# A change to a kernel

A Trainium2 kernel in raw Bass. Each change is traced through the code before it is run; then its result is given, and at the end why.

## The inputs

From the reference program:

~~~python
D_MODEL = 1024
BATCH = 1
SEQ = 1024
DEPTH = 2
DEC_BATCH = 8
DEC_SEQ = 8
PAST_LEN = 1024
PAGE_SIZE = 128
N_MIXERS = 2
N_A = (DEPTH + 1) // 2
N_B = DEPTH // 2
RW_HEAD = 64
RW_HEADS = D_MODEL // RW_HEAD
RW_DECAY_LORA = 64
RW_AAA_LORA = 64
RW_GATE_LORA = 160
RW_GN_EPS = 64e-5
ATT_GROUPS = ((128, 1), (512, 4), (2048, 16))
N_GROUPS = 3
ATT_HEADS = 8
ATT_HEAD_DIM = 64
ATT_WIDTH = ATT_HEADS * ATT_HEAD_DIM
ATT_SCALE = ATT_HEAD_DIM ** -0.5
ROT_DIM = ATT_HEAD_DIM // 4
ROPE_THETA = 500000.0
D_FF = 2816
CONV_W = 3
NORM_EPS = 1e-6
F32 = jnp.float32
kernel_name = 'hybrid_rwkv7_dilated_swa_convffn_step'
_drawn_inputs = setup_inputs
def setup_inputs(seed: int = 0) -> dict:
    key = jax.random.key(seed)
    ks = iter(jax.random.split(key, 64))
    nrm = lambda shape, scale=1.0: jax.random.normal(next(ks), shape, F32) * scale
    D = D_MODEL
    H, N = RW_HEADS, RW_HEAD
    F2 = 2 * D_FF
    wl = [min(w, PAST_LEN) for (w, _) in ATT_GROUPS]
    kvshape = lambda L: (N_B, DEC_BATCH, L, 2, ATT_HEADS, ATT_HEAD_DIM)
    return {
        'x_prompt': nrm((BATCH, SEQ, D)),
        'x_sample': nrm((DEC_BATCH, DEC_SEQ, D)),
        'state_shift': nrm((N_A, DEC_BATCH, D)),
        'state_wkv': nrm((N_A, DEC_BATCH, H, N, N), 0.3),
        'cache_kv_w128': nrm(kvshape(wl[0])),
        'cache_kv_w512': nrm(kvshape(wl[1])),
        'cache_kv_w2048': nrm(kvshape(wl[2])),
        'state_conv': nrm((DEPTH, DEC_BATCH, CONV_W - 1, F2)),
        'norm_g': 1.0 + nrm((DEPTH, 4, D), 0.05),
        'rw_mu': jax.random.uniform(next(ks), (N_A, 6, D), F32),
        'rw_wr': nrm((N_A, D, D), D ** -0.5),
        'rw_wk': nrm((N_A, D, D), D ** -0.5),
        'rw_wv': nrm((N_A, D, D), D ** -0.5),
        'rw_wo': nrm((N_A, D, D), D ** -0.5),
        'rw_w0': nrm((N_A, D), 0.5),
        'rw_w1': nrm((N_A, D, RW_DECAY_LORA), D ** -0.5),
        'rw_w2': nrm((N_A, RW_DECAY_LORA, D), 0.3 * RW_DECAY_LORA ** -0.5),
        'rw_a0': nrm((N_A, D), 0.5),
        'rw_a1': nrm((N_A, D, RW_AAA_LORA), D ** -0.5),
        'rw_a2': nrm((N_A, RW_AAA_LORA, D), 0.3 * RW_AAA_LORA ** -0.5),
        'rw_g1': nrm((N_A, D, RW_GATE_LORA), D ** -0.5),
        'rw_g2': nrm((N_A, RW_GATE_LORA, D), RW_GATE_LORA ** -0.5),
        'rw_kk': 0.85 + nrm((N_A, D), 0.05),
        'rw_ka': 1.0 + nrm((N_A, D), 0.05),
        'rw_rk': nrm((N_A, H, N), 0.1),
        'rw_lnx_g': 1.0 + nrm((N_A, D), 0.05),
        'rw_lnx_b': nrm((N_A, D), 0.02),
        'at_wqkv': nrm((N_B, D, 3 * N_GROUPS * ATT_WIDTH), D ** -0.5),
        'at_wo': nrm((N_B, ATT_WIDTH, D), ATT_WIDTH ** -0.5),
        'ff_wup': nrm((DEPTH, D, F2), D ** -0.5),
        'ff_conv_w': nrm((DEPTH, CONV_W, F2), CONV_W ** -0.5),
        'ff_conv_b': nrm((DEPTH, F2), 0.02),
        'ff_wdown': nrm((DEPTH, D_FF, D), D_FF ** -0.5),
    }
def setup_inputs(seed=0):
    import zlib
    import numpy as np
    out = dict(_drawn_inputs(seed))
    spreads = {}
    factors = {}
    for name, (base, spread) in spreads.items():
        noise = np.random.default_rng([zlib.crc32(name.encode()), seed]).standard_normal(out[name].shape)
        drawn = base * np.exp(spread * noise) if base else spread * noise
        out[name] = __import__('jax').numpy.asarray(drawn.astype(out[name].dtype))
    for name, factor in factors.items():
        out[name] = (out[name] * factor).astype(out[name].dtype)
    return out
~~~

## The kernel

This version passes the check below. Parts that the changes do not touch are left out, as marked.

~~~python
from contextlib import ExitStack
import numpy as np
import concourse.bass as bass
from concourse import mybir
F32 = mybir.dt.float32
ACT = mybir.ActivationFunctionType
ALU = mybir.AluOpType
AX = mybir.AxisListType
D, SEQ, NB, NS = 1024, 1024, 8, 8
P = 128
KT = D // P
T = SEQ + NB * NS
DFF = 2816
FT = DFF // P
PAIRS, HD, C = D // 128, 64, 64
NCH = T // C
GROUPS3 = ((128, 1), (512, 4), (2048, 16))
AP_ = 4
# ... lines 19 to 22 left out
TB = [(0, 384), (384, 384), (768, 320)]
class Machine:
    def __init__(self, nc, ctx):
# ... lines 26 to 31 left out
        self.tmp = sb("tmp", 5216)
        self.ng = sb("gains", 2 * 4 * KT)
        self.ident = sb("ident", P)
        self.ones = sb("ones", P)
        self.eps = sb("eps", 2)
        self.small = sb("small", 24)
        self.ps = ctx.enter_context(nc.psum_tensor("ps", [P, 8, 512], F32))
        self.norm_sems = [ctx.enter_context(nc.semaphore(f"norm_{n}")) for n in (
# ... lines 40 to 63 left out
    squared, summed, rooted, inverted, scaled = m.norm_sems
# ... lines 65 to 98 left out
def tail(m, a, layer, src, kt, weights, mixed, reload=None):
# ... lines 100 to 109 left out
    at = {u: n + 1 for n, u in enumerate(ups)}
    with ExitStack() as ctx:
        sem = lambda n: ctx.enter_context(nc.semaphore(f"t{layer}_{n}"))
# ... lines 113 to 115 left out
        vin = [sem(f"vec{s}") for s in range(2)]
# ... lines 117 to 123 left out
        stat, rooted, inverted, spread, applied = (sem(n) for n in ("stat", "rooted", "inverted", "spread", "applied"))
# ... lines 125 to 139 left out
        SQ, ACC, TMP = zip(buffers(m.big, 17 * T), buffers(m.tmp, 0))
# ... lines 141 to 356 left out
        def _(dve):
# ... lines 358 to 412 left out
            for f in range(FT):
# ... lines 414 to 418 left out
                for q, dst in enumerate((gate, cval)):
# ... lines 420 to 429 left out
                    for j in (1, 2):
                        for out, tap in parts:
                            dve.drain()
                            ins = dve.scalar_tensor_tensor(out=out, in0=tap(j), scalar=cw(j), in1=out, op0=ALU.mult, op1=ALU.add)
# ... lines 434 to 452 left out
def rwkv_inputs(m, a, scratch):
# ... lines 454 to 457 left out
    with ExitStack() as ctx:
        sem = lambda n: ctx.enter_context(nc.semaphore(f"in_{n}"))
# ... lines 460 to 465 left out
        lora = tiles(m.big, 16 * T, 3, T)
# ... lines 467 to 470 left out
        prev = tiles(m.tmp, KT * L1 + 48, KT, NB)
# ... lines 472 to 500 left out
        def _(dve):
# ... lines 502 to 504 left out
            for k in range(KT):
# ... lines 506 to 508 left out
                ins = dve.tensor_tensor(xs[:, :, 0], prev[:, k, :], hs[:, :, 0], ALU.subtract)
# ... lines 510 to 518 left out
        def _(pe):
            u = 0
            for j, cols in enumerate(((0, 64), (64, 128), (128, 256), (256, 288))):
                src = (0, 1, 0, 0)[j]
                lo = 64 if j == 1 else 0
# ... lines 524 to 548 left out
        def _(act):
            for j, (tile, lo, rows, func) in enumerate(((0, 0, 64, ACT.Tanh), (0, 64, 64, ACT.Copy),
                                                        (1, 0, 128, ACT.Sigmoid), (2, 0, 32, ACT.Sigmoid))):
                for b, (t0, n) in enumerate(TB):
                    act.wait_ge(product, 3 * j + b + 1)
                    act.activation(lora[lo:lo + rows, tile, t0:t0 + n], m.ps[lo:lo + rows, 3 * (j % 2) + b, 0:n],
                                   func).then_inc(copied, 1)
            with act.Fori(0, NU // 2) as i:
                for s in range(2):
                    for b, (t0, n) in enumerate(TB):
                        act.wait_ge(product, i * 6 + (12 + 3 * s + b + 1))
                        act.activation(stage[:, s, t0:t0 + n], m.ps[:, 3 * s + b, 0:n], ACT.Copy).then_inc(copied, 1)
def rwkv_core(m, a, scratch):
    nc = m.nc
    G3 = [(0, 6), (6, 12), (12, NCH)]
# ... lines 564 to 570 stand in the diff
                                                  (i, "x2"), (i, "y2")]
# ... lines 572 to 592 stand in the diff
    def numbered(first, before, after, end):
        order = list(first)
        for i in range(PAIRS):
# ... lines 596 to 598 left out
    SUMS = numbered([(0, "levels"), (0, "keys")], ["vars"], ([], ["keys"], ["W", "U"]), [(LAST, "vars")])
    ACTS = numbered([(0, "squares"), (0, "roots"), (0, "powers")], ["deviations", "deviation_roots"],
                    (["queries"], ["squares", "roots", "powers"], ["U"]), [(LAST, "deviations"), (LAST, "deviation_roots")])
    with ExitStack() as ctx:
        sem = lambda n: ctx.enter_context(nc.semaphore(f"rw_{n}"))
        ld_r = [sem(f"load_r{n}") for n in range(2)]
        consts, zeroed, ld_k, ld_v, ld_w, ld_g, ld_s, out_s = (
            sem(n) for n in ("consts", "zeroed", "load_k", "load_v", "load_lora", "load_gate", "load_state",
                             "state_out"))
        full, outd, outa, yfull, ytaken, am = (
            sem(n) for n in ("psum_full", "dve_out", "act_out", "y_full", "y_out", "level_mask"))
# ... lines 610 to 615 left out
        V, G, Kk, SG, A, LS, EP, EI, B, K = (row(m.big, n) for n in (0, 1, 2, 3, 4, 5, 6, 7, 8, 9))
        YT, SQ = row(m.big, 10), row(m.big, 11)
# ... lines 618 to 622 left out
        lora = tiles(m.big, 16 * T, 3, T)
        um, vm = (SQ[:, n * NB * HD:(n + 1) * NB * HD].rearrange("p (b v) -> p b v", b=NB) for n in range(2))
        offs = {"tmp": 0}
        def small(w):
            o = offs["tmp"]
            offs["tmp"] += w
            assert offs["tmp"] <= 5216
            return m.tmp[:, o:o + w]
# ... lines 631 to 637 left out
        lw = small(2 * P).rearrange("p (n j) -> p n j", n=2)
        lg = small(2 * P).rearrange("p (n j) -> p n j", n=2)
# ... lines 640 to 646 left out
        PW0, PA0, PKK, PKA, PRK, PLG, PLB = range(7)
        col = lambda i, j: pv[:, i, j:j + 1]
        bc = lambda ap, n: ap.unsqueeze(1).broadcast_to([ap.shape[0], n, ap.shape[1]])
        halves = ((0, 64), (64, 128))
        heads = (slice(0, 64), slice(64, 128))
        EVENTS = ("q0", "diff", "rkr", "inv", "ready")
        def prepared(i, event):
            return 5 * i + EVENTS.index(event) + 1
        def bank(i, st, g, c0=0, c1=None):
            n = G3[g][1] - G3[g][0] if c1 is None else c1
# ... lines 657 to 662 stand in the diff
            who, before = TAKEN[i, st]
            eng.wait_ge({"d": outd, "a": outa, "y": ytaken}[who], before + g + 1)
        block = ctx.enter_context(nc.Block())
        @block.sync
        def _(sp):
            def fetch(dst, n, signal):
                sp.dma_start(dst, scratch[n]).then_inc(signal, 16)
            sp.dma_start(lw, a["lw2"][0, :, 0:2, :]).then_inc(ld_w, 16)
            sp.dma_start(pv, a["pv"].rearrange("i p n -> p i n")).then_inc(consts, 16)
            fetch(Kk, PAIRS, ld_k)
# ... lines 673 to 675 left out
            for lo, hi in halves:
                sp.dma_start(lm[lo:hi], a["c_level"][lo:hi, :, lo:hi]).then_inc(consts, 16)
            fetch(Rt[0], 0, ld_r[0])
# ... lines 679 to 685 stand in the diff
                    sp.wait_ge(prep_d, prepared(i, "ready"))
                    fetch(Kk, PAIRS + i + 1, ld_k)
                    if i:
# ... lines 689 to 695 stand in the diff
                sp.dma_start(lg, a["lw2"][i, :, 2:4, :]).then_inc(ld_g, 16)
                if i:
                    sp.wait_ge(std, (i - 1) * 17 + 17)
                    sp.dma_start(a["o_state"][i - 1], sout).then_inc(out_s, 16)
                    sp.dma_start(sbc, a["s0c"][i]).then_inc(ld_s, 16)
                if i < LAST:
                    wait_full(sp, i, "vt", 2)
                    fetch(V, 2 * PAIRS + i + 1, ld_v)
            sp.wait_ge(std, LAST * 17 + 17)
            sp.dma_start(a["o_state"][LAST], sout).then_inc(out_s, 16)
            sp.wait_ge(out_s, 16 * PAIRS)
        @block.gpsimd
        def _(pool):
            pool.memset(qm, 0.0).then_inc(zeroed, 1)
            pool.wait_ge(consts, 9 * 16)
            for i in range(PAIRS):
                for g, (c0, c1) in enumerate(G3):
                    wait_taken(pool, i, "at", g)
                    pool.tensor_tensor(AMc[:, c0:c1, :], ATc[:, c0:c1, :], bc(lm[:, 0, :], c1 - c0), ALU.mult).then_inc(am, 1)
                pool.wait_ge(acts, ACTS[i, "U"])
                pool.tensor_tensor(um, bc(Us, NB), rowb.unsqueeze(2).broadcast_to([P, NB, HD]), ALU.mult)
                pool.tensor_tensor(vm, bc(VTc[:, SC, :], NB), rowb.unsqueeze(2).broadcast_to([P, NB, HD]),
# ... lines 718 to 728 stand in the diff
            def roots(j):
                act.wait_ge(small_ps, SUMS[j, "keys"])
                act.activation(rootk, m.ps[:, 6, 0:18], ACT.Sqrt).then_inc(acts, 1)
            def powers(j):
                act.wait_ge(prep_d, prepared(j, "diff"))
                act.activation(EP, LS, ACT.Exp, scale=-DEC)
                act.activation(SG, SG, ACT.Exp, scale=-DEC)
            def inverse_powers(j):
                wait_full(act, j, "bonus", 2)
                act.activation(EI, LS, ACT.Exp, scale=DEC)
                act.drain()
                act.activation(pend[j % 2][:, 0:PC], EP[:, C - 1:SEQ:C], ACT.Copy)
                act.activation(pend[j % 2][:, PC:PC + NB], EP[:, SEQ + NS - 1:T:NS], ACT.Copy).then_inc(acts, 1)
            def out(i, st, dst, scale=1.0):
                for g, (c0, c1) in enumerate(G3):
                    wait_full(act, i, st, g)
                    act.activation(dst[:, c0:c1, :], bank(i, st, g), ACT.Copy, scale=scale).then_inc(outa, 1)
            def take_y(i, g):
                t0, n = TB[g]
                act.wait_ge(yfull, 3 * i + g + 1)
                act.activation(YT[:, t0:t0 + n], flat(i, "Y", g), ACT.Copy).then_inc(ytaken, 1)
            def deviations(i):
                wait_taken(act, i, "mean", 2)
                act.activation(SQ, YT, ACT.Square).then_inc(acts, 1)
            def deviation_roots(i):
# ... lines 754 to 772 stand in the diff
                if i:
                    deviations(i - 1)
                out(i, "bt", BTc)
                if i:
                    deviation_roots(i - 1)
                out(i, "kt", KTc)
                out(i, "vt", VTc)
                act.wait_ge(prep_d, prepared(i, "ready"))
                dst = qm.rearrange("p (b x) -> p b x", x=C + NS)[:, :, 0:NS]
                act.activation(dst, Qt[i % 2][:, SEQ:T].rearrange("p (b s) -> p b s", b=NB), ACT.Copy).then_inc(acts, 1)
# ... lines 783 to 785 left out
                out(i, "bv", BVc)
# ... lines 787 to 792 left out
                out(i, "G", Gc, scale=-1.0)
                act.wait_ge(small_ps, SUMS[i, "U"])
# ... lines 795 to 810 stand in the diff
        @block.vector
        def _(dve):
            def normal_key(j):
# ... lines 814 to 825 stand in the diff
            def bonus_terms(j):
                dve.wait_ge(ld_r[j % 2], 16 * (j // 2 + 1))
                dve.drain()
                dve.scalar_tensor_tensor(out=EI, in0=Rt[j % 2], scalar=col(j, PRK), in1=Kk, op0=ALU.mult,
                                         op1=ALU.mult).then_inc(prep_d, 1)
            def inverse_norms(j):
                dve.wait_ge(acts, ACTS[j, "roots"])
                dve.tensor_scalar(invk, rootk, 1e-12, None, ALU.max)
                dve.drain()
                dve.reciprocal(invk, invk).then_inc(prep_d, 1)
            def unit_keys(j):
                for g, (t0, n) in enumerate(TB):
                    wait_full(dve, j, "kn", g)
                    dve.tensor_tensor(Qt[j % 2][:, t0:t0 + n], Qt[j % 2][:, t0:t0 + n], flat(j, "kn", g), ALU.mult).then_inc(outd, 1)
# ... lines 840 to 843 left out
                    dve.tensor_tensor(BB[j % 2][:, t0:t0 + n], V[:, t0:t0 + n], flat(j, "bonus", g), ALU.mult).then_inc(outd, 1)
# ... lines 845 to 860 left out
            def mask(i, st, which, dst):
                for g, (c0, c1) in enumerate(G3):
                    wait_full(dve, i, st, g)
                    for s0, s1, sampled in split(g):
                        ins = dve.tensor_tensor(dst[:, s0:s1, :], bank(i, st, g, s0 - c0, s1 - c0),
# ... lines 866 to 913 left out
            for i in range(PAIRS):
# ... lines 915 to 936 left out
                    dve.tensor_tensor(Xc[:, c0:c1, :], bc(two, c1 - c0), bank(i, "t0", g), ALU.subtract).then_inc(outd, 1)
# ... lines 938 to 982 left out
                for g, (c0, c1) in enumerate(G3):
# ... lines 984 to 986 left out
                    dve.tensor_tensor(r, r, bank(i, "RP", g, 0, c1 - c0), ALU.subtract).then_inc(outd, 1)
# ... lines 988 to 991 left out
                for c in range(1, PC):
                    dve.wait_ge(stp, i * 16 + c)
                    dst = Sc[:, c, :] if c < PC - 1 else sout[:, 8, :]
                    dve.scalar_tensor_tensor(out=dst, in0=m.ps[:, 6 + c % 2, 0:HD], scalar=pend[i % 2][:, c:c + 1],
                                             in1=Nc[:, c, :], op0=ALU.mult, op1=ALU.add).then_inc(std, 1)
# ... lines 997 to 999 left out
            finish(LAST)
        @block.tensor
# ... lines 1002 to 1022 stand in the diff
                    mm = pe.matmul(m.ps[:, bank_, 2 * j:2 * j + 2], src[:, t0:t0 + P], bones[:, 0:P:64], start=True, stop=True)
                mm.then_inc(small_ps, 1)
            def spread(i, st, inv):
                for g in range(3):
                    free(i, st, g)
                    for j in range(3 * g, 3 * g + 3):
                        rows = slice(0, P) if j < 8 else slice(64, P)
                        for h, r in enumerate(heads):
                            mm = pe.matmul(m.ps[r, 3 * SLOT[i, st] + g, (j - 3 * g) * P:(j - 3 * g) * P + (P if j < 8 else 64)],
                                           inv[rows, 2 * j + h:2 * j + h + 1].broadcast_to([P if j < 8 else 64, 64]),
                                           m.ident[rows, rows], start=True, stop=True)
                    mm.then_inc(full, 1)
# ... lines 1035 to 1042 left out
            def bonus(j):
# ... lines 1044 to 1056 left out
            def chunks(i, st, parts, before=None, last=NCH):
                for g, (c0, c1) in enumerate(G3):
# ... lines 1059 to 1067 left out
                    mm.then_inc(full, 1)
            def y_part(i, c, lhs, rhs, start, stop, width=(0, C)):
                g = [g for g, (c0, c1) in enumerate(G3) if c0 <= c < c1][0]
                for r in heads:
                    o = (c - G3[g][0]) * C
                    mm = pe.matmul(m.ps[r, 3 * SLOT[i, "Y"] + g, o + width[0]:o + width[1]], lhs[r], rhs[r],
                                   start=start, stop=stop, skip_group_check=True)
                return mm
            pe.wait_ge(consts, 9 * 16)
            for l in range(6):
                for r in heads:
# ... lines 1079 to 1094 stand in the diff
                pe.wait_ge(prep_d, prepared(i, "ready"))
                chunks(i, "at", [(Bc, Qch)])
                chunks(i, "kq", [(Kc, Qch)])
# ... lines 1098 to 1101 left out
                chunks(i, "bt", [(Bc, two)])
# ... lines 1103 to 1109 left out
                chunks(i, "bv", [(KQc, VTc)], lambda g: (wait_taken(pe, i, "vt", g), wait_taken(pe, i, "kq", g)))
# ... lines 1111 to 1155 left out
                for c in range(1, PC):
                    pe.wait_ge(std, i * 17 + c)
                    for r in heads:
                        mm = pe.matmul(m.ps[r, 6 + c % 2, 0:HD], Ec[r, c, :], Sc[r, c - 1, :], start=True, stop=True)
                    mm.then_inc(stp, 1)
                    if c == 1:
                        wait_taken(pe, i, "RP", 2)
# ... lines 1163 to 1174 stand in the diff
                    for r in heads:
                        mm = pe.matmul(m.ps[r, 6, :], lhs[r, SC, :], rhs[r].rearrange("p b v -> p (b v)"), start=(q == 0), stop=(q == 1))
                mm.then_inc(stp, 1)
# ... lines 1178 to 1180 left out
AO_TILE = 13
def prompt_attention(m, a, scratch):
    nc = m.nc
    SLOTS = [(i, g) for i in range(AP_) for g in range(3)]
# ... lines 1185 to 1189 left out
    TAKEN, counts = {}, {"a": 0, "d": 0}
    for s, p in PIECES:
        who = "d" if p[0] in ("rQ", "rK") else "a"
        counts[who] += 1
        TAKEN[s, p] = (who, counts[who])
    with ExitStack() as ctx:
        sem = lambda n: ctx.enter_context(nc.semaphore(f"pa_{n}"))
        consts, proj, pta, ptd, roped, kvst = (
            sem(n) for n in ("consts", "proj", "proj_act", "proj_dve", "roped", "kv_stored"))
        sfull, biased, maxed, expd, ptfull, pt, nfull, ntaken = (
            sem(n) for n in ("scores", "biased", "maxed", "exp", "pt_psum", "pt", "out_psum", "out"))
        diff, wexp = sem("diff"), sem("weight_exp")
        wl = [sem(f"wl{n}") for n in range(3)]
        bt = lambda n: m.big[:, n * T:(n + 1) * T]
        Q, K, V, R, QP, COS, SIN = [bt(0), bt(4)], [bt(1), bt(5)], bt(2), bt(3), bt(6)[:, 0:SEQ], bt(20), bt(21)
        rows = {"Q": Q, "K": K, "V": [V, V]}
        NMZ0 = [tiles(m.big, 7 * T, 3, T), tiles(m.tmp, 0, 3, SEQ)]
        NMZ12 = [tiles(m.big, 10 * T, 3, T), tiles(m.big, 17 * T, 3, T)]
        AO = tiles(m.big, AO_TILE * T, AP_, T)
# ... lines 1209 to 1211 left out
        nm = m.tmp[:, o + 512:o + 528].rearrange("p (i h) -> p i h", i=8)
        zz = m.tmp[:, o + 528:o + 544].rearrange("p (i h) -> p i h", i=8)
        Vt = m.tmp[:, o + 544:o + 544 + 8 * P].rearrange("p (n j) -> p n j", n=8)
        wt = [tiles(m.w, n * D, KT, P) for n in range(3)]
        SM = [m.w[:, 3 * D + s * 1024:3 * D + s * 1024 + 512].rearrange("p (h k) -> p h k", h=2) for s in range(2)]
# ... lines 1217 to 1237 left out
        def wait_taken(eng, s, p):
            who, count = TAKEN[s, p]
            eng.wait_ge(pta if who == "a" else ptd, count)
# ... lines 1241 to 1264 left out
        def _(pe):
# ... lines 1266 to 1283 left out
            def transposes(s, p):
# ... lines 1285 to 1287 left out
                for n in range(4 * p[1], 4 * p[1] + 4):
                    for half, lhs in stationary(V, g, n):
                        dst = m.ps[half, ring(s, p), (n % 4) * P:(n % 4 + 1) * P]
# ... lines 1291 to 1305 left out
            def scores(s, n):
                g = SLOTS[s][1]
                if n == 0:
                    pe.wait_ge(roped, 2 * s + 2)
                if 8 * s + n >= 2:
                    pe.wait_ge(biased, 8 * s + n - 1)
                for q, kt in ((0, before(g, n)), (1, n)):
                    for h in range(2):
                        r = slice(64 * h, 64 * h + 64)
                        if kt is None:
                            continue
                        lhs = tok(Q[s % 2][r], g, n) if g < 2 else QP[r, n * P:(n + 1) * P]
                        mm = pe.matmul(m.ps[:, 2 + 2 * (n % 2) + h, q * P:(q + 1) * P], lhs, tok(K[s % 2][r], g, kt),
                                       start=True, stop=True)
                mm.then_inc(sfull, 1)
            def turn(s, n):
                g = SLOTS[s][1]
                pe.wait_ge(expd, 8 * s + n + 1)
                if 8 * s + n >= 1:
                    pe.wait_ge(pt, 8 * s + n)
                for h in range(2):
                    for q in range(2):
                        if q or before(g, n) is not None:
                            mm = pe.transpose(m.ps[:, 6, (2 * h + q) * P:(2 * h + q + 1) * P],
                                              SM[n % 2][:, h, q * P:(q + 1) * P], m.ident[:, :])
                mm.then_inc(ptfull, 1)
# ... lines 1332 to 1367 left out
        def _(act):
# ... lines 1369 to 1381 left out
            def exps(s, n):
                act.wait_ge(maxed, 8 * s + n + 1)
                lo = 0 if before(SLOTS[s][1], n) is not None else P
                for h in range(2):
                    ins = act.activation(SM[n % 2][:, h, lo:2 * P], SM[n % 2][:, h, lo:2 * P], ACT.Exp,
                                         bias=nm[:, n, h:h + 1], accum_out=zz[:, n, h:h + 1])
                ins.then_inc(expd, 1)
            def take_turned(s, n):
# ... lines 1390 to 1393 left out
                lo = 0 if before(SLOTS[s][1], n) is not None else 1
# ... lines 1395 to 1417 left out
        def _(dve):
            def turned(s, p):
# ... lines 1420 to 1435 left out
            def bias(s, n):
                g = SLOTS[s][1]
                lo, k0 = (0, 0) if before(g, n) is not None else (P, 1)
# ... lines 1439 to 1442 left out
                mk = masks[:, k0:2, :].rearrange("p n k -> p (n k)") if g < 2 else masks[:, 2, :]
# ... lines 1444 to 1448 left out
            def take_values(s, n):
                i, g = SLOTS[s]
                dve.wait_ge(nfull, 8 * s + n + 1)
                src = m.ps[:, 7, 0:3 * P].rearrange("p (c q) -> p c q", c=3)
                if g == 2:
                    src = src.rearrange("p c (r j) -> p c r j", r=2)
# ... lines 1455 to 1486 left out
            for s, (i, g) in enumerate(SLOTS):
                for n in range(10):
# ... lines 1489 to 1492 left out
                    if s + 1 < NSLOT:
                        for p in STEPS[n]:
                            if p[0] in ("rQ", "rK"):
                                turned(s + 1, p)
                    if n >= 2:
                        take_values(s, n - 2)
            for n in range(10):
                merge(AP_ - 1, n)
def sampled_attention(m, a, scratch):
    nc = m.nc
    NK, CW = 9, (320, 512, 512)
# ... lines 1504 to 1514 stand in the diff
        vv = [m.big[:, o:o + w9].rearrange("p (n c) -> p n c", n=NK) for o in (2 * w9, 17 * T)]
# ... lines 1516 to 1635 stand in the diff
    with ExitStack() as ctx:
        m = Machine(nc, ctx)
        load_constants(m, a)
# ... lines 1639 to 1651 left out
def _constants():
# ... lines 1653 to 1685 left out
    turned = (e < 16)[:, None]
# ... lines 1687 to 1693 left out
    for rnd in range(NB // 2):
# ... lines 1695 to 1741 left out
    c0 = np.asarray(inp["cache_kv_w128"])[0]
# ... lines 1743 to 1754 left out
    cw, cb, st = (np.asarray(inp[n]) for n in ("ff_conv_w", "ff_conv_b", "state_conv"))
# ... lines 1756 to 1758 left out
    st = st.reshape(2, NB, 2, 2, FT, P)
# ... lines 1760 to 1778 left out
    st = o["o_state"].reshape(PAIRS, 2, HD, 9, HD).transpose(3, 0, 1, 4, 2).reshape(9, 2 * PAIRS, HD, HD)
# ... lines 1780 to 1787 left out
~~~

## The check

Each version is built for the chip and then run in the instruction-level simulator with its race detector on. The run must end, and the outputs must be finite and agree with the reference within bounds. A version can fail by a data race, a semaphore race, a deadlock, NaN or inf, wrong values, a read of memory that it has not written, or a refusal by the build. The simulator fills memory that was never written with NaN and refuses most reads of bytes that still belong to an earlier tile.

## Change 1, to the kernel above

~~~diff
--- before.py
+++ after.py
@@ -564,7 +564,7 @@
     PC = NCH - 1
     SC = NCH - 1
     LAST = PAIRS - 1
-    PIPE = [(0, "sig"), (0, "a"), (0, "kn"), (0, "bonus"), (1, "sig"), (1, "a")]
+    PIPE = [(0, "sa"), (0, "kn"), (0, "bonus"), (1, "sa")]
     for i in range(PAIRS):
         PIPE += [(i, "at"), (i, "kq")] + ([(i - 1, "mean")] if i else []) + [(i, "rb"), (i, "rk"), (i, "bt"), (i, "kt"), (i, "vt")]
         PIPE += ([(i - 1, "vn")] if i else []) + [(i, "qt"), (i, "bv"), (i, "t0"), (i, "t1"), (i, "x1"), (i, "y1"), (i, "t2"),
@@ -572,21 +572,21 @@
         PIPE += ([(i + 1, "kn")] if i < LAST else []) + [(i, "t3"), (i, "x3"), (i, "y3")]
         PIPE += ([(i + 1, "bonus")] if i < LAST else []) + [(i, "t4"), (i, "x4"), (i, "y4"), (i, "t5"), (i, "y5"), (i, "G"),
                                                             (i, "H"), (i, "E"), (i, "N"), (i, "RP"), (i, "Y")]
-        PIPE += ([(i + 2, "sig"), (i + 2, "a")] if i + 2 < PAIRS else []) + [(i, "g")]
+        PIPE += ([(i + 2, "sa")] if i + 2 < PAIRS else []) + [(i, "g")]
     PIPE += [(LAST, "mean"), (LAST, "vn")]
-    BY_ACT = {"sig", "a", "g", "bt", "kt", "vt", "qt", "bv", "G"}
+    BY_ACT = {"sa", "g", "bt", "kt", "vt", "qt", "bv", "G"}
     SLOT, BEFORE, FULL, TAKEN = {}, {}, {}, {}
     slot, last, counts = 1, {}, {"d": 0, "a": 0, "y": 0, "full": 0}
     for n, (i, st) in enumerate(PIPE):
         prev = PIPE[n - 1][1] if n else None
-        if not (n > 6 and (st == "a" or st == "g" and prev == "a" or st == "at")):
+        if not (st == "g" and prev == "sa" or st == "at"):
             slot = 1 - slot
         SLOT[i, st] = slot
         BEFORE[i, st] = last.get(slot)
         last[slot] = (i, st)
         who = "y" if st == "Y" else "a" if st in BY_ACT else "d"
         TAKEN[i, st] = (who, counts[who])
-        counts[who] += 3
+        counts[who] += 6 if st == "sa" else 3
         if st != "Y":
             FULL[i, st] = counts["full"]
             counts["full"] += 3
@@ -657,6 +657,8 @@
             return m.ps[:, 3 * SLOT[i, st] + g, c0 * C:n * C].rearrange("p (c s) -> p c s", s=C)
         def flat(i, st, g):
             return m.ps[:, 3 * SLOT[i, st] + g, 0:TB[g][1]]
+        def both(i, q):
+            return m.ps[:, 3 * SLOT[i, "sa"] + q % 3, 0:TB[q // 2][1]]
         def wait_full(eng, i, st, g):
             eng.wait_ge(full, FULL[i, st] + g + 1)
         def wait_taken(eng, i, st, g):
@@ -679,7 +681,7 @@
             fetch(V, 2 * PAIRS, ld_v)
             fetch(Rt[1], 1, ld_r[1])
             sp.dma_start(sbc, a["s0c"][0]).then_inc(ld_s, 16)
-            wait_full(sp, 0, "a", 2)
+            wait_full(sp, 0, "sa", 2)
             sp.dma_start(lw, a["lw2"][1, :, 0:2, :]).then_inc(ld_w, 16)
             for i in range(PAIRS):
                 if i < LAST:
@@ -689,7 +691,7 @@
                         sp.wait_ge(yfull, 3 * i)
                         fetch(Rt[(i + 1) % 2], i + 1, ld_r[(i + 1) % 2])
                 if i + 2 < PAIRS:
-                    wait_full(sp, i + 1, "a", 2)
+                    wait_full(sp, i + 1, "sa", 2)
                     sp.dma_start(lw, a["lw2"][i + 2, :, 0:2, :]).then_inc(ld_w, 16)
                 if i:
                     wait_full(sp, i - 1, "g", 2)
@@ -718,11 +720,15 @@
                                    ALU.mult).then_inc(masked, 1)
         @block.scalar
         def _(act):
-            def gate(i, st, dst, bias, g):
+            def gates(i):
+                for g, (t0, n) in enumerate(TB):
+                    wait_full(act, i, "sa", g)
+                    for q, (dst, bias) in enumerate(((SG, PW0), (A, PA0))):
+                        act.activation(dst[:, t0:t0 + n], both(i, 2 * g + q), ACT.Sigmoid, bias=col(i, bias)).then_inc(outa, 1)
+            def out_gate(i, g):
                 t0, n = TB[g]
-                wait_full(act, i, st, g)
-                func, extra = (ACT.Copy, {}) if bias is None else (ACT.Sigmoid, {"bias": col(i, bias)})
-                act.activation(dst[:, t0:t0 + n], flat(i, st, g), func, **extra).then_inc(outa, 1)
+                wait_full(act, i, "g", g)
+                act.activation(G[:, t0:t0 + n], flat(i, "g", g), ACT.Copy).then_inc(outa, 1)
             def squares(j):
                 act.wait_ge(prep_d, prepared(j, "q0"))
                 act.activation(EP, Qt[j % 2], ACT.Square).then_inc(acts, 1)
@@ -754,19 +760,13 @@
                 act.wait_ge(small_ps, SUMS[i, "vars"])
                 act.activation(rootv, m.ps[:, 7, 0:18], ACT.Sqrt, bias=m.eps[:, 1:2], scale=1.0 / HD).then_inc(acts, 1)
             act.wait_ge(consts, 9 * 16)
-            for g in range(3):
-                gate(0, "sig", SG, PW0, g)
-            for g in range(3):
-                gate(0, "a", A, PA0, g)
+            gates(0)
             squares(0)
             roots(0)
             powers(0)
             inverse_powers(0)
             act.wait_ge(prep_d, prepared(0, "ready"))
-            for g in range(3):
-                gate(1, "sig", SG, PW0, g)
-            for g in range(3):
-                gate(1, "a", A, PA0, g)
+            gates(1)
             act.wait_ge(zeroed, 1)
             for i in range(PAIRS):
                 ahead = i + 1 if i < LAST else None
@@ -795,16 +795,14 @@
                 act.activation(Us, m.ps[:, 7, 0:HD], ACT.Copy, scale=-1.0).then_inc(acts, 1)
                 if i + 2 < PAIRS:
                     act.wait_ge(prep_d, prepared(i + 1, "ready"))
-                    for g in range(3):
-                        gate(i + 2, "sig", SG, PW0, g)
-                    for g in range(3):
-                        gate(i + 2, "a", A, PA0, g)
+                    gates(i + 2)
                 if i:
                     act.wait_ge(done, i)
                 take_y(i, 0)
-                for g in range(3):
-                    gate(i, "g", G, None, g)
+                out_gate(i, 0)
+                out_gate(i, 1)
                 take_y(i, 1)
+                out_gate(i, 2)
                 take_y(i, 2)
             deviations(LAST)
             deviation_roots(LAST)
@@ -814,12 +812,12 @@
                 dve.wait_ge(ld_k, 16 * (j + 1))
                 dve.tensor_scalar(Qt[j % 2], Kk, col(j, PKK), None, ALU.mult).then_inc(prep_d, 1)
             def decays(j):
-                wait_taken(dve, j, "sig", 2)
+                wait_taken(dve, j, "sa", 4)
                 dve.tensor_tensor_scan(LS, reset, SG, 0.0, ALU.mult, ALU.add)
                 dve.drain()
                 dve.tensor_tensor(SG, LS, SG, ALU.subtract).then_inc(prep_d, 1)
             def keys(j):
-                wait_taken(dve, j, "a", 2)
+                wait_taken(dve, j, "sa", 5)
                 dve.tensor_scalar(EI, A, -1.0, col(j, PKA), ALU.add, ALU.mult)
                 dve.drain()
                 dve.scalar_tensor_tensor(out=Kk, in0=EI, scalar=1.0, in1=Kk, op0=ALU.add, op1=ALU.mult)
@@ -1002,21 +1000,33 @@
         def _(pe):
             def free(i, st, g):
                 if BEFORE[i, st] is not None:
-                    wait_taken(pe, *BEFORE[i, st], g)
+                    wait_taken(pe, *BEFORE[i, st], g + 3 if BEFORE[i, st][1] == "sa" else g)
             def project(i, st, g, parts):
                 t0, n = TB[g]
                 free(i, st, g)
                 for q, (lhs, rhs) in enumerate(parts):
                     mm = pe.matmul(flat(i, st, g), lhs, rhs[:, t0:t0 + n], start=(q == 0), stop=(q == len(parts) - 1))
                 mm.then_inc(full, 1)
-            def decay_gate(i, g):
+            def gates(i, g):
+                t0, n = TB[g]
                 pe.wait_ge(ld_w, 16 * (i + 1))
-                project(i, "sig", g, [(lw[0:64, 0, :], lora[0:64, 0, :])])
-            def key_gate(i, g):
-                project(i, "a", g, [(lw[64:128, 1, :], lora[64:128, 0, :])])
-            def out_gate(i, g):
-                pe.wait_ge(ld_g, 16 * (i + 1))
-                project(i, "g", g, [(lg[:, 0, :], lora[:, 1, :]), (lg[0:32, 1, :], lora[0:32, 2, :])])
+                for q in (2 * g, 2 * g + 1):
+                    if q >= 3:
+                        wait_taken(pe, i, "sa", q - 3)
+                    elif BEFORE[i, "sa"] is not None:
+                        wait_taken(pe, *BEFORE[i, "sa"], q)
+                for c in heads:
+                    for q, r in enumerate(heads):
+                        mm = pe.matmul(both(i, 2 * g + q)[c], lw[r, q, c], lora[r, 0, t0:t0 + n], start=True, stop=True)
+                mm.then_inc(full, 1)
+            def out_gate(i, g, part):
+                t0, n = TB[g]
+                if part == 0:
+                    pe.wait_ge(ld_g, 16 * (i + 1))
+                    free(i, "g", g)
+                    pe.matmul(flat(i, "g", g), lg[:, 0, :], lora[:, 1, t0:t0 + n], start=True, stop=False)
+                else:
+                    pe.matmul(flat(i, "g", g), lg[0:32, 1, :], lora[0:32, 2, t0:t0 + n], start=False, stop=True).then_inc(full, 1)
             def sums(src, bank_):
                 for j in range(9):
                     t0 = min(j * P, T - P)
@@ -1079,16 +1089,12 @@
                     mm = pe.matmul(m.ps[r, 7, l * C:(l + 1) * C], lm[r, l, :], two[r], start=True, stop=True)
             mm.then_inc(small_ps, 1)
             for g in range(3):
-                decay_gate(0, g)
-            for g in range(3):
-                key_gate(0, g)
+                gates(0, g)
             key_sums(0)
             key_norms(0)
             bonus(0)
             for g in range(3):
-                decay_gate(1, g)
-            for g in range(3):
-                key_gate(1, g)
+                gates(1, g)
             for i in range(PAIRS):
                 ahead = i + 1 if i < LAST else None
                 Qch, Rch = ch(Qt[i % 2]), ch(Rt[i % 2])
@@ -1163,12 +1169,10 @@
                     mm = y_part(i, c, Sc[:, c - 1, :], Rch[:, c, :], False, True)
                     if c in (5, 11, 15):
                         mm.then_inc(yfull, 1)
-                    if c <= 3 and i + 2 < PAIRS:
-                        decay_gate(i + 2, c - 1)
-                    if 4 <= c <= 6 and i + 2 < PAIRS:
-                        key_gate(i + 2, c - 4)
-                    if 7 <= c <= 9:
-                        out_gate(i, c - 7)
+                    if c in (1, 3, 5) and i + 2 < PAIRS:
+                        gates(i + 2, c // 2)
+                    if c in (7, 8, 9, 11, 12, 13):
+                        out_gate(i, (c - 7) // 2 if c < 10 else (c - 8) // 2, (0, 1, 0, None, 1, 0, 1)[c - 7])
                 pe.wait_ge(std, i * 17 + PC)
                 pe.wait_ge(masked, i + 1)
                 for q, (lhs, rhs) in enumerate(((BTc, um), (KTc, vm))):
@@ -1504,11 +1508,12 @@
     ROUNDS = NB // 2
     with ExitStack() as ctx:
         sem = lambda n: ctx.enter_context(nc.semaphore(f"sa_{n}"))
-        qkv_in, zeroed, vtfull, vtaken, mk, qrow, sfull, biased, maxed, expd, normed, ptfull, pt, ofull, otaken = (
-            sem(n) for n in ("qkv_in", "zeroed", "v_psum", "v_tok", "mask", "q_rows", "scores", "biased", "maxed",
-                             "exp", "normed", "pt_psum", "pt", "out_psum", "out"))
+        qkv_in, base_in, zeroed, vtfull, vtaken, queries, sfull, biased, maxed, expd, inverted, ptfull, pt, ofull, otaken, turned, placed = (
+            sem(n) for n in ("qkv_in", "mask_in", "zeroed", "v_psum", "v_tok", "queries", "scores", "biased", "maxed",
+                             "exp", "inverted", "pt_psum", "pt", "out_psum", "out", "out_turned", "placed"))
         kin = [sem(f"k{b}") for b in range(2)]
         vin = [sem(f"v{b}") for b in range(2)]
+        mk = [sem(f"mask{b}") for b in range(2)]
         AO = tiles(m.big, AO_TILE * T, AP_, T)
         w9 = NK * 512
         kt = [m.big[:, b * w9:(b + 1) * w9].rearrange("p (n k) -> p n k", n=4) for b in range(2)]
@@ -1516,120 +1521,170 @@
         small = lambda o, w: m.h[:, o:o + w]
         q12, k12, v12 = (small(768 * n, 768).rearrange("p (g c t) -> p g c t", g=3, c=AP_) for n in range(3))
         vs = small(2304, 1536).rearrange("p (g c) -> p g c", g=3)
-        qr = small(3840, 1536).rearrange("p (b g c r) -> p b g c r", b=2, g=3, c=AP_)
-        nm, zz, rz = (small(5376 + n, 1) for n in range(3))
+        qr = small(3840, ROUNDS * 768).rearrange("p (i b g c r) -> p i b g c r", i=ROUNDS, b=2, g=3, c=AP_)
+        nm, zz, rz = (small(6912 + n, 1) for n in range(3))
         ss = m.w[:, 0:sum(CW)]
         ptb = m.w[:, 1344:1344 + 12 * P].rearrange("p (n r) -> p n r", n=12)
+        outs = m.w[:, 2880:2880 + 2 * P].rearrange("p (b e) -> p b e", b=2)
         mask = m.tmp[:, 0:sum(CW)]
+        mnew = [m.tmp[:, 1344 + 192 * n:1344 + 192 * n + 192] for n in range(2)]
+        lane = lambda c: slice(32 * c, 32 * c + 32)
         block = ctx.enter_context(nc.Block())
         @block.sync
         def _(sp):
+            def keys(i, b):
+                sp.dma_start(kt[b], a["kT"][2 * i + b]).then_inc(kin[b], 16)
+            def vals(i, b):
+                sp.dma_start(vv[b], a["vc"][2 * i + b]).then_inc(vin[b], 16)
+            def by_lane(rnd, lo, hi, dst, signal):
+                src = a["c_smask"][rnd, :, lo:hi].rearrange("(b c r) k -> c b r k", b=2, c=AP_)
+                for c in range(AP_):
+                    sp.dma_start(dst[lane(c)], src[c]).then_inc(signal, 16)
+            keys(0, 0)
             for n, t in enumerate((q12, k12, v12)):
                 sp.dma_start(t.rearrange("p g c t -> p (g c) t"), scratch[n].rearrange("n p t -> p n t")).then_inc(qkv_in, 16)
-            with sp.Fori(0, ROUNDS) as i:
+            keys(0, 1)
+            by_lane(0, 0, sum(CW), mask, base_in)
+            by_lane(0, P, 320, mnew[0], mk[0])
+            for b in range(2):
+                vals(0, b)
+            by_lane(1, P, 320, mnew[1], mk[1])
+            for i in range(1, ROUNDS):
+                sp.wait_ge(sfull, i)
                 for b in range(2):
-                    sp.wait_ge(sfull, i * 1 + 1)
-                    sp.dma_start(kt[b], a["kT"][bass.ds(i * 2 + b, 1)].rearrange("a p n k -> p (a n) k")).then_inc(kin[b], 16)
-                sp.wait_ge(biased, i * 3 + 3)
-                sp.dma_start(mask, a["c_smask"][bass.ds(i, 1)].rearrange("a p k -> p (a k)")).then_inc(mk, 16)
+                    keys(i, b)
+                if i >= 2:
+                    sp.wait_ge(biased, 3 * (i - 2) + 3)
+                    by_lane(i, P, 320, mnew[i % 2], mk[i % 2])
                 for b in range(2):
-                    sp.wait_ge(ofull, i * 1 + 1)
-                    sp.dma_start(vv[b], a["vc"][bass.ds(i * 2 + b, 1)].rearrange("a p n k -> p (a n) k")).then_inc(vin[b], 16)
+                    sp.wait_ge(ofull, 2 * (i - 1) + b + 1)
+                    vals(i, b)
         @block.gpsimd
         def _(pool):
-            pool.memset(small(3840, 1536), 0.0).then_inc(zeroed, 1)
+            pool.memset(small(3840, ROUNDS * 768), 0.0).then_inc(zeroed, 1)
+            pool.wait_ge(zeroed, 1)
+            pool.memset(vs[64:P], 0.0).then_inc(zeroed, 1)
+            pool.wait_ge(zeroed, 2)
+            pool.memset(ptb[64:P, NK:12, :], 0.0).then_inc(zeroed, 1)
         @block.tensor
         def _(pe):
-            pe.sem_inc(sfull, 1)
-            pe.sem_inc(ofull, 1)
             pe.wait_ge(qkv_in, 48)
             for g in range(3):
                 for c in range(AP_):
-                    mm = pe.transpose(m.ps[0:64, g, c * P:(c + 1) * P], v12[:, g, c, :], m.ident[:, :])
+                    mm = pe.transpose(m.ps[0:64, 3 + g, c * P:(c + 1) * P], v12[:, g, c, :], m.ident[:, :])
                 mm.then_inc(vtfull, 1)
-            pe.wait_ge(vtaken, 3)
-            with pe.Fori(0, ROUNDS) as i:
-                pe.wait_ge(qrow, i * 1 + 1)
+            def scores(i):
                 for b in range(2):
-                    pe.wait_ge(kin[b], i * 16 + 16)
-                    rows = slice(64 * b, 64 * b + 64)
-                    if b == 0:
-                        pe.wait_ge(biased, i * 3 + 3)
-                    jobs = [(0, 0, P, 0, lambda c: kt[b][:, c, 0:P])]
-                    for g in range(3):
-                        jobs.append((0, P + 64 * g, 64, g, lambda c, g=g: k12[:, g, c, :]))
-                    jobs.append((1, 0, 512, 1, lambda c: kt[b][:, c, P:P + 512]))
-                    jobs.append((2, 0, 512, 2, lambda c: kt[b][:, c, P + 512:P + 1024]))
-                    for bank, c0, n, g, rhs in jobs:
+                    pe.wait_ge(kin[b], 16 * (i + 1))
+                if i == 0:
+                    pe.wait_ge(queries, 1)
+                else:
+                    pe.wait_ge(biased, 3 * i)
+                jobs = [(0, 0, P, 0, lambda b, c: kt[b][:, c, 0:P])]
+                for g in range(3):
+                    jobs.append((0, P + 64 * g, 64, g, lambda b, c, g=g: k12[:, g, c, :]))
+                jobs.append((1, 0, 512, 1, lambda b, c: kt[b][:, c, P:P + 512]))
+                jobs.append((2, 0, 512, 2, lambda b, c: kt[b][:, c, P + 512:P + 1024]))
+                for bank, c0, n, g, rhs in jobs:
+                    for b in range(2):
                         for c in range(AP_):
-                            mm = pe.matmul(m.ps[rows, bank, c0:c0 + n], qr[:, b, g, c, :], rhs(c), start=(c == 0), stop=(c == AP_ - 1))
+                            mm = pe.matmul(m.ps[lane(c), bank, c0:c0 + n], qr[:, i, b, g, c, :], rhs(b, c), start=(b == 0), stop=(b == 1))
                 mm.then_inc(sfull, 1)
-                pe.wait_ge(normed, i * 1 + 1)
+            def turn(i):
+                pe.wait_ge(expd, i + 1)
+                if i == 0:
+                    pe.wait_ge(vtaken, 3)
+                else:
+                    pe.wait_ge(pt, 4 * i)
+                    pe.wait_ge(placed, i)
                 cols = [(0, P)] + [(320 + P * n, P) for n in range(8)] + [(P + 64 * n, 64) for n in range(3)]
                 for n, (c0, w) in enumerate(cols):
-                    mm = pe.transpose(m.ps[0:w, 3 + n // 4, (n % 4) * P:(n % 4 + 1) * P] if n < 8 else
-                                      m.ps[0:w, 5, (n - 8) * P:(n - 7) * P], ss[:, c0:c0 + w], m.ident[:, :])
+                    mm = pe.transpose(m.ps[0:w, 3 + n // 4, (n % 4) * P:(n % 4 + 1) * P], ss[:, c0:c0 + w], m.ident[:, :])
                     if n in (3, 7, 11):
                         mm.then_inc(ptfull, 1)
+            def weigh(i, b):
+                pe.wait_ge(vin[b], 16 * (i + 1))
+                if b == 0:
+                    pe.wait_ge(zeroed, 3)
+                    pe.wait_ge(vtaken, 3)
+                    pe.wait_ge(pt, 4 * i + 4)
+                if b == 0 and i:
+                    pe.wait_ge(otaken, 2 * i)
+                for n in range(12):
+                    for c in range(AP_):
+                        rhs = vv[b][:, n, c * P:(c + 1) * P] if n < NK else vs[:, n - NK, c * P:(c + 1) * P]
+                        mm = pe.matmul(m.ps[lane(c), 6 + b, 0:P], ptb[:, n, lane(c)], rhs, start=(n == 0), stop=(n == 11))
+                mm.then_inc(ofull, 1)
+            def place(i):
                 for b in range(2):
-                    pe.wait_ge(vin[b], i * 16 + 16)
-                    for c in range(AP_):
-                        for n in range(12):
-                            if n < NK:
-                                lhs, rhs = vv[b][:, n, c * P:(c + 1) * P], ptb[:, n, 64 * b + 16 * c:64 * b + 16 * c + 16]
-                            else:
-                                lhs, rhs = vs[0:64, n - NK, c * P:(c + 1) * P], ptb[0:64, n, 64 * b + 16 * c:64 * b + 16 * c + 16]
-                            if b == 0 and c == 0 and n in (0, 4, 8):
-                                pe.wait_ge(pt, i * 4 + (n // 4 + 1 if n < 8 else 4))
-                            mm = pe.matmul(m.ps[:, 7, (4 * b + c) * 16:(4 * b + c + 1) * 16], lhs, rhs, start=(n == 0), stop=(n == 11))
-                mm.then_inc(ofull, 1)
+                    pe.wait_ge(otaken, 2 * i + b + 1)
+                    mm = pe.transpose(m.ps[:, 3, b * P:(b + 1) * P], outs[:, b, :], m.ident[:, :])
+                mm.then_inc(turned, 1)
+            for i in range(ROUNDS):
+                scores(i)
+                turn(i)
+                for b in range(2):
+                    weigh(i, b)
+                place(i)
         @block.scalar
         def _(act):
             for g in range(3):
                 act.wait_ge(vtfull, g + 1)
-                act.activation(vs[0:64, g, :], m.ps[0:64, g, :], ACT.Copy).then_inc(vtaken, 1)
-            with act.Fori(0, ROUNDS) as i:
-                act.wait_ge(maxed, i * 1 + 1)
+                act.activation(vs[0:64, g, :], m.ps[0:64, 3 + g, :], ACT.Copy).then_inc(vtaken, 1)
+            for i in range(ROUNDS):
+                act.wait_ge(maxed, i + 1)
                 act.activation(ss, ss, ACT.Exp, bias=nm, accum_out=zz).then_inc(expd, 1)
                 for n, (lo, hi, bank) in enumerate(((0, 4, 3), (4, 8, 4))):
-                    act.wait_ge(ptfull, i * 3 + n + 1)
+                    act.wait_ge(ptfull, 3 * i + n + 1)
+                    if i and n == 0:
+                        act.wait_ge(ofull, 2 * i)
                     act.activation(ptb[:, lo:hi, :].rearrange("p n r -> p (n r)"), m.ps[:, bank, :], ACT.Copy).then_inc(pt, 1)
-                act.wait_ge(ptfull, i * 3 + 3)
+                act.wait_ge(ptfull, 3 * i + 3)
                 act.activation(ptb[:, 8, :], m.ps[:, 5, 0:P], ACT.Copy).then_inc(pt, 1)
                 act.activation(ptb[0:64, 9:12, :].rearrange("p n r -> p (n r)"), m.ps[0:64, 5, P:4 * P], ACT.Copy).then_inc(pt, 1)
+                act.wait_ge(inverted, i + 1)
+                for b in range(2):
+                    act.wait_ge(ofull, 2 * i + b + 1)
+                    if i:
+                        act.wait_ge(turned, i)
+                    act.activation(outs[:, b, :], m.ps[:, 6 + b, 0:P], ACT.Copy, scale=rz).then_inc(otaken, 1)
         @block.vector
         def _(dve):
             dve.wait_ge(zeroed, 1)
             dve.wait_ge(qkv_in, 48)
-            for _n in range(3):
-                dve.nop().then_inc(biased, 1)
-            with dve.Fori(0, ROUNDS) as i:
-                dve.wait_ge(sfull, i * 1 + 1)
-                for c in range(AP_):
+            for i in range(ROUNDS):
+                for b in range(2):
                     for h in range(2):
-                        for g in range(3):
-                            src = q12[64 * h:64 * h + 64, g, c, bass.ds(i * 16, 16)].rearrange("p (b t) -> p b t", b=2)
-                            r0 = (2 * c + h) * NS
-                            ins = dve.tensor_copy(qr[64 * h:64 * h + 64, :, g, c, r0:r0 + NS], src)
-                ins.then_inc(qrow, 1)
-                dve.wait_ge(mk, i * 16 + 16)
-                dve.wait_ge(sfull, i * 1 + 2)
+                        r0 = 16 * b + NS * h
+                        t0 = (2 * i + b) * NS
+                        ins = dve.tensor_copy(qr[64 * h:64 * h + 64, i, b, :, :, r0:r0 + NS], q12[64 * h:64 * h + 64, :, :, t0:t0 + NS])
+            ins.then_inc(queries, 1)
+            dve.wait_ge(base_in, 64)
+            for i in range(ROUNDS):
+                dve.wait_ge(mk[i % 2], 64 * (i // 2 + 1))
+                dve.tensor_copy(mask[:, P:320], mnew[i % 2])
+                dve.wait_ge(sfull, i + 1)
+                if i:
+                    dve.wait_ge(ptfull, 3 * i)
+                dve.drain()
                 c0 = 0
                 for n in range(3):
                     dve.scalar_tensor_tensor(out=ss[:, c0:c0 + CW[n]], in0=m.ps[:, n, 0:CW[n]], scalar=SCALE,
                                              in1=mask[:, c0:c0 + CW[n]], op0=ALU.mult, op1=ALU.add).then_inc(biased, 1)
                     c0 += CW[n]
-                dve.wait_ge(biased, i * 3 + 6)
+                dve.wait_ge(biased, 3 * i + 3)
                 dve.tensor_reduce(nm, ss, AX.X, ALU.max, negate=True).then_inc(maxed, 1)
-                dve.wait_ge(expd, i * 1 + 1)
-                dve.reciprocal(rz, zz)
-                dve.drain()
-                dve.tensor_scalar(ss, ss, rz, None, ALU.mult).then_inc(normed, 1)
-                dve.wait_ge(ofull, i * 1 + 2)
+                dve.wait_ge(expd, i + 1)
+                if i:
+                    dve.wait_ge(otaken, 2 * i)
+                dve.reciprocal(rz, zz).then_inc(inverted, 1)
+                dve.wait_ge(turned, i + 1)
                 for h in range(2):
-                    src = m.ps[64 * h:64 * h + 64, 7, 0:P].rearrange("p (b c g t) -> p b c g t", b=2, c=AP_, g=2)[:, :, :, h, :]
                     for b in range(2):
-                        dve.tensor_copy(AO[64 * h:64 * h + 64, :, bass.ds(i * 16 + (SEQ + 8 * b), NS)], src[:, b])
+                        src = m.ps[64 * h:64 * h + 64, 3, b * P:(b + 1) * P].rearrange("p (c b h t) -> p c b h t", c=AP_, b=2, h=2)
+                        t0 = SEQ + (2 * i + b) * NS
+                        ins = dve.tensor_copy(AO[64 * h:64 * h + 64, :, t0:t0 + NS], src[:, :, b, h, :])
+                ins.then_inc(placed, 1)
 def hybrid_step(nc, a):
     rkv = nc.dram_tensor("rkv_scratch", [3 * PAIRS, P, T], F32, kind="Internal").ap()
     qkv = nc.dram_tensor("qkv_scratch", [3, 3 * AP_, P, NB * NS], F32, kind="Internal").ap()
~~~

### Trace

1. Hunks in order.
 - PIPE, BY_ACT, SLOT, TAKEN: "sig" and "a" merge into "sa" (6 takes, 3 fulls, one slot), and `at` never toggles.
 - `both`: piece q sits in bank q%3 of the slot.
 - sync: its waits name "sa".
 - scalar: `gates` and `out_gate`, with `take_y(i, 1)` moved.
 - vector: waits sa 4 and sa 5.
 - tensor: `free` gains +3; `gates` and a split `out_gate` at new c values.
 - sampled_attention: semaphores `base_in, queries, inverted, turned, placed, mk[0..1]`; qr for all rounds; `outs`, `mnew`; 32-row lanes; unrolled rounds; output in banks 6 and 7, turned in bank 3.

2. Slots. sa0→0, kn0→1, bonus0→0, sa1→1, at0→1, kq0→0. BEFORE[sa1] is kn0 and BEFORE[at0] is sa1. In a middle pair RP, Y, sa(i+2), g(i), at(i+1) run as s, 1-s, s, s, s. So sa follows RP, g follows sa and at follows g, while Y holds the other three banks. For i=6,7 there is no sa, so g toggles away from Y and follows RP.

3. `gates` on PE. g=0 writes q0→bank 0 and q1→bank 1; g=1 writes q2→bank 2 and q3→bank 0; g=2 writes q4→bank 1 and q5→bank 2. Waits: q0..q2 on BEFORE's takes 0..2, q3..q5 on sa takes 0..2. ACT emits takes in q order, two per g, after `wait_full(act, i, "sa", g)`. Each reused bank therefore waits for its own read. `free` with g+3 waits for the last reader of bank g. DVE's index 4 is the last SG write and 5 the last A write.

4. Operands. `lw[r, q, c]` with q=0 is rows 0:64, and with q=1 rows 64:128, as in the removed calls. Do two row tiles share a bank? The Trainium skill's PSUM page says that two TensorE writes from different row tiles of one tiling mode into one bank and 32-partition quadrant raise a collision. Here q selects both row half and bank, so at one time each bank sees one row half; the second use of bank 0 (q3) comes only after ACT's take of q0. The two c halves write different quadrants.

5. Deadlock question: PE at c=3 waits for sa take 0, and ACT reaches `gates(i + 2)` only after `prepared(i + 1, "ready")`. If DVE gave "ready" after its c loop, PE would hang. The old text also waited for sig's take at c=4 (same slot for "a"), behind the same ACT wait, and DVE's loop body as printed has no preparation in it. Thus "ready" must precede that loop, or the passing version would have stopped. For sa1, PE waits at g=1 for ready(0), which its next printed wait, `pe.wait_ge(prep_d, prepared(i, "ready"))`, also needs; bonus(0) is already issued.

6. `out_gate` schedule: c=7 (0,0), 8 (0,1), 9 (1,0), 11 (1,1), 12 (2,0), 13 (2,1). The tuple index c-7 gives 0,1,0,–,1,0,1, so c=11→1, 12→0, 13→1. Each group is start then stop, with intervening matmuls in other banks. ACT takes y0 (c=5), g0 (8), g1 (11), y1 (11), g2 (13), y2 (15): monotone, no cycle. The reload of `lw` waits for sa full 2, after all reads; `lg` waits for g full 2.

7. A is now written earlier than before, interleaved with SG. Both follow the same ACT wait on "ready", and no wait protecting A alone stood between them. This closes; the full list of A's readers is partly left out.

8. Sampled space. qr spans 3840..6912 and nm, zz, rz end at 6915 in `m.h`; its size is left out. `outs` spans 2880..3136 in `m.w`, which SM already uses to 4608. `mnew` ends at 1728 of 5216. vv[0] ends at 13824, below AO at 14144.

9. Scores. qr columns are 16b+8h+t in each 32-row lane c, zero elsewhere by the memset (`zeroed` 1). Start at b=0, stop at b=1: only one batch is nonzero per column, so the sum is right. Lanes are quadrants, so starts do not disturb each other; in bank 0 each job is complete before the next start clears bits, and data stays. `queries` rises on the last copy of a strict FIFO engine.

10. Masks. Source row 64b+16c+r goes to row 32c+16b+r, matching qr. base_in: four DMAs, wait 64, all of them. mk[0]: 64, then 128 at i=2, issued only after biased 3, past the first wait and copy. mk[1] likewise after biased 6. The copy to `mask[:, P:320]` is followed by `dve.drain()`. Do columns 0:128 and 320:1344 vary by round? The constants' lines are left out; those columns describe cached keys, whose mask naturally does not depend on batch. Source shape is [2,16,K] against destination [32,K]: element counts and order agree, and the destination's partitions are in dim 0. The Trainium skill does not say whether the builder wants equal shapes.

11. Turn. Columns n=0..11 go to banks 3..5 at (n%4)·128, the last three 64 high. Round 0 waits vtaken 3; later rounds wait pt 4i and placed i, covering ACT's reads of 3..5 and DVE's read of bank 3. ss is rewritten after ptfull 3i.

12. Weigh. New-token tiles contract 128 rows: vs[0:64] by ACT, vs[64:] by Pool, ptb[0:64, 9:12] by ACT, ptb[64:] by Pool, with waits vtaken 3, pt 4i+4, zeroed 3. No row is unwritten. ptb's overwrite waits ofull 2i. Banks 6 and 7 wait otaken 2i. Rows of the other batch are finite and dropped.

13. Output. outs[:, b] is scaled by rz after inverted i+1, and overwritten only after turned i. rz is rewritten after otaken 2i. The transpose gives columns (c b h t), and `src[:, :, b, h, :]` is [64,4,8], equal to AO's slice. Bank 3 was drained by pt before `place`.

14. Loads. keys(i) wait sfull i, vals(i,b) wait ofull 2(i-1)+b+1. For i=1..3 each wait needs only the previous round. PE, ACT and DVE per round run scores, bias, exp, turn, pt, weigh, inverted, otaken, place, placed: no cycle.

15. Forecast: no fault found. The riskiest accesses are the sa bank reuse, closed by `wait_taken(pe, i, "sa", q - 3)`, and the full-height contraction, closed by `pe.wait_ge(zeroed, 3)`. Remaining doubts are the unequal DMA shapes and the unseen mask columns. A pass is expected.

Verdict before the run: it passes the check (chance of passing: 77 in 100).

### Result

The version passed the check. It also gave the right result on a Trainium2 chip.

## Why change 1 passed

A near version failed with a data race:

~~~text
PsumBankConflict: PSUM bank conflict (core 0): PE WRITE(ps) and the earlier DVE READ(ps) both use PSUM bank 0, partitions 0-31, and nothing orders them: the earlier instruction is DVE instruction #2134 and engine PE is only synchronized with DVE instructions through #2132.
Prior Instruction I-26312 : DVE TensorCopy out=[dt.float32@sb_big_set+15176:[[23936, 64], [1088, 4], [1, 8]]] in=[dt.float32@ps_set+144:[[4096, 64], [32, 4], [1, 8]]] 
[cut]
~~~

From that version to this one:

~~~diff
--- before.py
+++ after.py
@@ -1597,4 +1597,5 @@
                 else:
                     pe.wait_ge(pt, 4 * i)
+                    pe.wait_ge(placed, i)
                 cols = [(0, P)] + [(320 + P * n, P) for n in range(8)] + [(P + 64 * n, 64) for n in range(3)]
                 for n, (c0, w) in enumerate(cols):
@@ -1618,7 +1619,5 @@
                 for b in range(2):
                     pe.wait_ge(otaken, 2 * i + b + 1)
-                    if b == 0 and i:
-                        pe.wait_ge(placed, i)
-                    mm = pe.transpose(m.ps[:, 0, b * P:(b + 1) * P], outs[:, b, :], m.ident[:, :])
+                    mm = pe.transpose(m.ps[:, 3, b * P:(b + 1) * P], outs[:, b, :], m.ident[:, :])
                 mm.then_inc(turned, 1)
             for i in range(ROUNDS):
@@ -1683,5 +1682,5 @@
                 for h in range(2):
                     for b in range(2):
-                        src = m.ps[64 * h:64 * h + 64, 0, b * P:(b + 1) * P].rearrange("p (c b h t) -> p c b h t", c=AP_, b=2, h=2)
+                        src = m.ps[64 * h:64 * h + 64, 3, b * P:(b + 1) * P].rearrange("p (c b h t) -> p c b h t", c=AP_, b=2, h=2)
                         t0 = SEQ + (2 * i + b) * NS
                         ins = dve.tensor_copy(AO[64 * h:64 * h + 64, :, t0:t0 + NS], src[:, :, b, h, :])
~~~

The easiest break was PSUM reuse around the new output transpose. `place` writes it, DVE reads it back into `AO`, and PE already runs the next round.

In the near version the transpose went to bank 0. The next PE work, `scores(i+1)`, writes bank 0 after waiting only for `kin` and `biased` 3(i+1). Neither wait depends on round i's `AO` copies: the `biased` increments precede them on DVE, and the key loads wait only for `sfull`. The wait on `placed` stood later, inside `place`.

The message fits this. The input offset 144 is 128 + 16, so b=1, h=0. The output offset 15176 is 14144 + 1032, so round 0. The PE write is likely one of `scores(1)`; the message does not name its line.

Here the transpose goes to bank 3 and `scores` touches only banks 0 to 2, whose last DVE readers are counted by `biased`. Bank 3's next writer is `turn`, which now has `pe.wait_ge(placed, i)`. `placed` is raised by the last of the four copies, and DVE is strict FIFO. In the same round, `place` follows ACT's read of bank 3 through `pe.wait_ge(pt, 4 * i + 4)` in `weigh`.

The deciding rule is that two engines on one bank and 32-partition quadrant must be ordered. It comes from the message and the Trainium skill's PSUM page.

The trace in hindsight. The forecast was right. Step 11 decided it: banks 3 to 5 wait for `pt` 4i and `placed` i, "covering ACT's reads of 3..5 and DVE's read of bank 3". Step 13 closes the other direction. Step 15 ranked other accesses as riskiest, but the real one had been closed.



Recounted: `qr` ends at 3840 + 3072 = 6912, and `mk` reaches 64 and then 128 per buffer. The `out_gate` parts fall at c = 7, 8, 9, 11, 12, 13.

Step 5 inferred the place of "ready" from left-out lines. Step 10 guessed that the columns outside P to 320 do not vary by round, and left the DMA shape [2, 16, K] against [32, K] open. The pass settles the shape for the build and the guess for the tested inputs.

To carry over. When a result is put into a PSUM bank that an earlier phase of the same loop also uses, find the next round's first writer of that bank and check that it waits for the result's last reader, not merely for that phase's own earlier readers.
